# A change to a kernel

A Trainium2 kernel in raw Bass. Each change is traced through the code before it is run; then its result is given, and at the end why.

## The inputs

From the reference program:

~~~python
D_MODEL = 1024
BATCH = 1
SEQ = 256
DEPTH = 2
GDN_HEADS = 8
GDN_DK = 128
GDN_DV = 128
GDN_QK = GDN_HEADS * GDN_DK
GDN_WIDTH = GDN_HEADS * GDN_DV
GDN_CONV_CH = 2 * GDN_QK + GDN_WIDTH
CONV_WIDTH = 5
CHUNK = 64
DIFF_HEADS = 8
DIFF_DH = 64
DIFF_DV = 2 * DIFF_DH
DIFF_QK = DIFF_HEADS * 2 * DIFF_DH
DIFF_WIDTH = DIFF_HEADS * DIFF_DV
Q_BLOCK = 128
ROPE_THETA = 500000.0
ROPE_DIM = DIFF_DH // 4
EPS = 1e-6
_SEG = (GDN_QK, GDN_QK, GDN_WIDTH, 4 * GDN_HEADS, GDN_WIDTH,
        DIFF_QK, DIFF_QK, DIFF_WIDTH, DIFF_WIDTH, D_MODEL, D_MODEL)
N_IN = sum(_SEG)
SPLIT_IDX = tuple(sum(_SEG[:i + 1]) for i in range(len(_SEG) - 1))
DEPTH_2 = 1
MIX_WIDTH = D_MODEL
POOL_WIDTH = MIX_WIDTH // 2
POOL_WINDOWS = (2, 4, 8, 16)
N_POOL_GROUPS = len(POOL_WINDOWS)
POOL_GROUP_DIM = POOL_WIDTH // N_POOL_GROUPS
ATTN_WIDTH = MIX_WIDTH - POOL_WIDTH
HEAD_DIM = 64
N_ATTN_HEADS = ATTN_WIDTH // HEAD_DIM
DILATED_BRANCHES = ((128, 1), (512, 4), (2048, 16))
ATTN_BLOCK = 128
def setup_inputs(seed=0):
    out = dict(first_inputs(seed))
    for name, value in second_inputs(seed + 1).items():
        if name != "x":
            out[name + "_2"] = value
    return out
def setup_inputs(seed=0):
    import zlib
    import numpy as np
    out = dict(_drawn_inputs(seed))
    spreads = {}
    factors = {'diff_subln_w': 3.834,
     'b_router_2': 2.678,
     'b_gate_up_2': 8.0,
     'b_down_2': 8.0,
     'g_ple_2': 7.592}
    for name, (base, spread) in spreads.items():
        noise = np.random.default_rng([zlib.crc32(name.encode()), seed]).standard_normal(out[name].shape)
        drawn = base * np.exp(spread * noise) if base else spread * noise
        out[name] = __import__('jax').numpy.asarray(drawn.astype(out[name].dtype))
    for name, factor in factors.items():
        out[name] = (out[name] * factor).astype(out[name].dtype)
    return out
~~~

## The kernel

This version passes the check below. Parts that the changes do not touch are left out, as marked.

~~~python
import math
from contextlib import ExitStack
import numpy as np
import concourse.bass as bass
from concourse import mybir
F32 = mybir.dt.float32
I32 = mybir.dt.int32
ALU = mybir.AluOpType
ACT = mybir.ActivationFunctionType
AXX = mybir.AxisListType.X
P = 128
S = 256
NT = S // P
D = 1024
KC = D // P
DEPTH = 2
H = 8
PAIRS = 4
NB = 512
CH = 3 * D
CB = CH // P
TAPS = 5
# ... lines 23 to 32 left out
NE = 32
# ... lines 34 to 43 left out
DIFF_SCALE = 64 ** -0.5
C_ID, C_TRI, C_STRICT, C_IOTA, C_LVL = 0, 128, 384, 512, 640
C_M16 = C_LVL + (TOP - 1) * 2 * P
C_BLK = C_M16 + 2 * P
C_ID16 = C_BLK + HALF
C_MISC = C_ID16 + BASE
C_N = C_MISC + 14
V_NORM, V_MIX, V_FFN, V_PLE, V_FIN, V_POOL, V_N = 0, 16, 24, 32, 40, 48, 52
# ... lines 52 to 58 stand in the diff
    i = np.arange(P)[None, :]
    c = np.zeros((P, C_N), np.float32)
    c[:, C_ID:C_ID + P] = j == i
    c[:, C_TRI:C_TRI + P] = j <= i
    c[:, C_TRI + P:C_TRI + 2 * P] = j >= i
    c[:, C_STRICT:C_STRICT + P] = j < i
    c[:, C_IOTA:C_IOTA + P] = i % CAP
    for n in range(TOP - 1):
# ... lines 67 to 102 left out
def block_kernel(nc, a, out):
    ctx = ExitStack()
    with ctx:
        def sb(name, shape, dt=F32):
            return ctx.enter_context(nc.sbuf_tensor(name, shape, dt))
        sems = {}
        def s(name):
            if name not in sems:
# ... lines 111 to 118 stand in the diff
            return next(s(name) for name, signals in ONCE.items() if signal in signals)
        def await_once(eng, signal):
            for name, signals in ONCE.items():
                if signal in signals:
                    eng.wait_ge(s(name), signals.index(signal) + 1)
        class Steps:
            def __init__(self, eng, name):
                self.eng, self.sem, self.base, self.n = eng, s(name), 0, 0
# ... lines 127 to 133 left out
            def link(self, ins):
                self.do(ins)
                self.fence()
# ... lines 137 to 155 left out
        ident = c_main[:, C_ID:C_ID + P]
# ... lines 157 to 194 left out
        def view(at, n):
            return region[:, at:at + n]
# ... lines 197 to 270 left out
        ptok = view(2048, 512).rearrange("p (t c) -> p t c", t=NT)
        pT = view(2560, 512).rearrange("p (k t) -> p k t", k=2)
# ... lines 273 to 283 left out
            return view(at, NT * NE).rearrange("p (t e) -> p t e", t=NT)
        logits, m_gt, m_eq, msk, gates, pre0, pre1, ranks = (te(8128 + 64 * n) for n in range(8))
        top8 = view(8640, 16).rearrange("p (t e) -> p t e", t=NT)
        rt = view(8656, 16)
        gatesT = view(8672, 256)
        rkx = view(8928, 320).rearrange("p (t e) -> p t e", t=NT)
        gx = view(9248, 320).rearrange("p (t e) -> p t e", t=NT)
        rkx_f, gx_f = view(8928, 320), view(9248, 320)
        brow = view(7808, 32)
# ... lines 293 to 298 stand in the diff
        grow_l = view(16768, 1024)
        pb = [ctx.enter_context(nc.psum_tensor(f"bank{n}", [P, NB], F32)) for n in range(8)]
        block = ctx.enter_context(nc.Block())
        LAYER_TILES, seen = [], [0] * SLOTS
        for pos in range(26):
            slot = pos % LAYER_SLOTS
            LAYER_TILES.append((slot, seen[slot]))
            seen[slot] += 1
# ... lines 307 to 334 left out
        lay = "(k p) n -> p k n"
        @block.sync
        def _(sp):
            def load(dst, src, name, **kw):
                sp.dma_start(dst, src, **kw).then_inc(s(name), 16)
            load(c_main[:, C_ID:C_TRI], a["c_main"][:, C_ID:C_TRI], "vec_in")
            load(wk(0)[V_NORM:V_MIX, 0:P], a["norm_w"].rearrange("l (k p) -> (l k) p", p=P), "vec_in")
            for t in range(NT):
                load(x[:, t, :], a["x"][0, t * P:(t + 1) * P, :], "x_in")
            for l in range(DEPTH):
                load(wk(0)[0:TAPS * CB, (1 + l) * P:(2 + l) * P], a["conv_w"][l].rearrange("w (b p) -> (w b) p", p=P), "x_in")
            def gain_rows():
                for row, name in ((V_MIX, "g_mix_2"), (V_FFN, "g_ffn_2"), (V_PLE, "g_ple_2"), (V_FIN, "final_norm_w")):
                    src = a[name] if name != "final_norm_w" else a[name].rearrange("(l n) -> l n", l=1)
                    load(gains[row - V_MIX:row - V_MIX + 8, :], src.rearrange("l (k p) -> (l k) p", p=P), "const_in")
                load(gains[V_POOL - V_MIX:V_N - V_MIX, :], a["pool_scale_2"].rearrange("l (k p) -> (l k) p", p=P), "const_in")
            def wab_in(l, name):
                load(wab[:, l * 256:(l + 1) * 256].rearrange("p (k n) -> p k n", k=KC),
                     a["w_in"][l, :, AB:AB + 4 * H].rearrange(lay, p=P), name)
            read = {}
            def load_tile(dst, src, slot, reader):
                if slot in read:
                    sp.wait_ge(s(read[slot][0]), read[slot][1])
                load(dst, src, f"w_in_slot{slot}")
                read[slot] = reader
            for l in range(DEPTH):
                for pos in range(26):
                    slot = LAYER_TILES[pos][0]
                    load_tile(slot_w(slot), tile_src(l, pos).rearrange(lay, p=P), slot, tile_read(l, pos))
                    if l == 0 and pos == 0:
                        wab_in(0, "wab_in")
                    if l == 0 and pos == 1:
                        load(c_main[:, C_TRI:C_MISC], a["c_main"][:, C_TRI:C_MISC], "const_in")
                        load(rel[0:32, :], a["rel_bias_2"], "const_in")
                        load(bucket, a["c_bucket"], "const_in")
                        gain_rows()
                        wab_in(1, "const_in")
                    if pos == 5:
                        sp.wait_ge(s("gpT_sb"), l + 1)
                        load(rows_scratch, gpT, "rows_stored")
                        sp.wait_ge(s("rows_stored"), 16 * (l + 1))
                        for rows_of, dst, name in ((0, E_all, "g_rows_in"), (4 * H, LT_all, "b_rows_in")):
                            load(dst.rearrange("p h u c -> p (h u c)"),
                                 rows_scratch[rows_of:rows_of + 4 * H, :].rearrange("(o r) c -> o (r c)", o=1).broadcast_to([P, 4 * H * P]), name)
                    if l == 0 and pos == 6:
                        sp.wait_ge(s("bias_rows"), H)
                        for h0, h1 in ((0, 5), (5, H)):
                            load(scratch[h0:h1].rearrange("h p n -> p h n"),
                                 wk(bias_at[h0], h1 - h0).rearrange("p (h n) -> p h n", n=NB), "bias_stored")
            sp.wait_ge(s("z_gated"), 8 * DEPTH)
            load(grow_l, a["final_norm_w"].rearrange("(o n) -> o n", o=1).broadcast_to([P, D]), "fnorm_in")
            for n in range(4):
                c = (n + 1) % 4 * NB
                load_tile(slot_w(MIX_SLOTS[n]), a["w_in_2"][0, :, c:c + NB].rearrange(lay, p=P), MIX_SLOTS[n], ("z2_ps", 2 * (n + 1)))
            read[5] = ("x_added", 4 * DEPTH)
            for n in range(2):
                load_tile(slot_w(MIX_SLOTS[4 + n]), a["w_out_2"][0, :, n * NB:(n + 1) * NB].rearrange(lay, p=P),
                          MIX_SLOTS[4 + n], ("xm_ps", n + 3))
            sp.wait_ge(s("x_added"), 4 * DEPTH)
            load(band, a["c_band"].rearrange("(t p) (g c) -> p t g c", p=P, g=4), "mix_in")
            load(count.rearrange("p (t c) -> p t c", t=NT), a["c_count"].rearrange("(t p) c -> p t c", p=P), "mix_in")
            load(wpool, a["w_pool_2"][0].rearrange("g p c -> p g c"), "mix_in")
            sp.wait_ge(s("bias_stored"), 32)
            sp.wait_ge(s("x_final"), NT)
            for t in range(NT):
                src = bass.AP(scratch.tensor, 255 - t * P, [[NB - 1, P], [P * NB, H], [1, S]])
                load(bias2.rearrange("p (h t k) -> p h t k", h=H, t=NT)[:, :, t, :], src, "mix_in")
            gate_up_src = a["w_gate_up_2"][0].rearrange("e d n -> (e d) n")
            down_src = a["w_down_2"][0].rearrange("e d n -> (e d) n")
            def expert_tile(T, e):
# ... lines 405 to 407 left out
                else:
                    src = down_src[ds(e * D + (j - 4) * 512, 512), :].rearrange("(p k) n -> p (k n)", k=4)
                load(slot_mem(slot), src, f"w_in_slot{slot}")
            for T in range(4):
                sp.wait_ge(s(read[SEQ[T]][0]), read[SEQ[T]][1])
                expert_tile(T, 0)
            await_once(sp, "pooled")
            load(wr, a["w_router_2"][0].rearrange("(k p) e -> p k e", p=P), "ffn_in")
# ... lines 416 to 423 stand in the diff
            load(one_of, a["c_one_of"], "bias_in")
            for T in range(4, 8):
                expert_tile(T, T // 6)
            for T in range(8, 6 * GROUP):
                sp.wait_ge(s("tile_used"), T + 1)
                expert_tile(T, T // 6)
            sp.wait_ge(s("rounds_known"), 1)
            rounds = sp.value_load(rounds_i[0:1, 0:1], min_val=1, max_val=ROUNDS)
            n_groups = sp.snap(rounds * (NE // GROUP))
            with sp.Fori(1, n_groups) as r:
                e = sp.snap(r % (NE // GROUP))
                for T in range(6 * GROUP):
                    sp.wait_ge(s("tile_used"), r * (6 * GROUP) + (T + 1))
                    expert_tile(T, e * GROUP + T // 6)
            n_items = sp.snap(rounds * NE)
            sp.wait_ge(s("tile_used"), n_items * 6 + 1)
            load(slot_mem(SEQ[0])[:, 0:2048].rearrange("p (k n) -> p k n", k=2), a["w_ple_proj_2"][0].rearrange(lay, p=P), f"w_in_slot{SEQ[0]}")
            for n in range(2):
                sp.wait_ge(s("tile_used"), n_items * 6 + (2 + n))
                load(slot_w(SEQ[1 + n]), a["w_ple_gate_2"][0, :, n * NB:(n + 1) * NB].rearrange(lay, p=P), f"w_in_slot{SEQ[1 + n]}")
            sp.wait_ge(s("y_sb"), n_items)
            load(grow_g, a["g_final_2"].rearrange("(o n) -> o n", o=1).broadcast_to([P, D]), "ple_in")
            for u in range(4):
                t, g = divmod(u, 2)
                sp.wait_ge(s("y_final"), u + 1)
                load(out[0][t * P:(t + 1) * P, g * NB:(g + 1) * NB], x[:, t, g * NB:(g + 1) * NB], "stored")
            sp.wait_ge(s("stored"), 16 * 4)
        @block.tensor
        def _(pe):
# ... lines 453 to 456 left out
            def transpose16(src, n, ready=None, bank=0, between=None):
                for t in range(NT):
                    if ready:
                        pe.wait_ge(s(ready[0]), ready[1] + t * ready[2])
                    for kp in range(4):
                        for kk in range(2):
                            last = pe.transpose(pb[bank + kp][:, (2 * kk + t) * P:(2 * kk + t + 1) * P], src(t, 2 * kp + kk), ident)
                        if t == NT - 1:
                            last.then_inc(s("tr_ps"), 1)
                if between:
                    between()
                pe.wait_ge(s("tr_act"), 2 * (n + 1))
                pe.wait_ge(s("tr_dve"), 2 * (n + 1))
            def product(dst, lhs, w, n_k=KC):
                for k in range(n_k):
                    mm = pe.matmul(dst, lhs(k), w(k), start=(k == 0), stop=(k == n_k - 1))
                return mm
# ... lines 474 to 478 left out
            def blk(ap):
                return lambda t, k: ap[:, t, k * P:(k + 1) * P]
            await_once(pe, "ones_set")
            pe.wait_ge(s("vec_in"), 16 * 2)
            pe.transpose(pb[0][:, 0:V_MIX], wk(0)[0:V_MIX, 0:P], ident[0:V_MIX, 0:V_MIX]).then_inc(once("vec_ps"), 1)
            pe.wait_ge(s("x_in"), 16 * (NT + DEPTH))
            for l in range(DEPTH):
                last = pe.transpose(pb[1][:, l * P:l * P + TAPS * CB], wk(0)[0:TAPS * CB, (1 + l) * P:(2 + l) * P],
                                    ident[0:TAPS * CB, 0:TAPS * CB])
            last.then_inc(once("taps_ps"), 1)
            for l in range(DEPTH):
                hb = l * H
                transpose16(blk(x), 3 * l, ("x_added", 4 * l - 2, 2) if l > 0 else None, 4 if l == 0 else 0)
# ... lines 492 to 496 left out
                if l == 0:
                    await_once(pe, "taps_sb")
                else:
                    ab_product()
                for u in range(12):
# ... lines 502 to 505 left out
                    for b in range(2):
                        c = (2 * (u % 2) + b) * P
                        mm = product(pb[u % 4][:, b * S:(b + 1) * S], lambda k: w[:, k, c:c + P], lambda k: hT[:, k, :])
                    mm.then_inc(s("qkv_ps"), 1)
                    if u == 0:
# ... lines 511 to 514 left out
                        for t in range(NT):
                            mm = pe.matmul(pb[4][:, t * P:(t + 1) * P], rr_in[:, t, :], ident, start=True, stop=True)
# ... lines 517 to 533 left out
                    elif l == 0 and u == 3:
                        pe.wait_ge(s("const_in"), 16 * 9)
                        pe.transpose(pb[6][:, 0:V_N - V_MIX], gains, ident[0:V_N - V_MIX, 0:V_N - V_MIX]).then_inc(once("gain_ps"), 1)
                    elif u == 4:
                        pe.wait_ge(s("gp_sb"), l + 1)
                        pe.transpose(pb[5][0:64, P:2 * P], gp, ident).then_inc(s("gpT_ps"), 1)
# ... lines 540 to 553 left out
                for u in range(12):
# ... lines 555 to 561 left out
                    mm = product(pb[u % 4][:, :], lambda k: hT[:, k, t * P:(t + 1) * P], lambda k: w[:, k, :])
# ... lines 563 to 633 left out
                def attention_qk(n):
# ... lines 635 to 639 left out
                    for i, src in enumerate((qb, kb)):
                        for t in range(NT):
                            mm = pe.transpose(pb[4][:, (2 * i + t) * P:(2 * i + t + 1) * P], src[:, t, n * P:(n + 1) * P], ident)
                    mm.then_inc(s("at_qkT_ps"), 1)
                def scores(n):
                    pe.wait_ge(s("at_qkT"), hb + n + 1)
                    if hb + n > 0:
                        pe.wait_ge(s("at_y"), hb + n)
# ... lines 648 to 652 left out
                def kv_rows(n):
                    pe.wait_ge(s("at_qkT"), hb + n + 1)
                    for t in range(NT):
                        pe.transpose(pb[4][:, t * P:(t + 1) * P], head_rows(1, n, t), ident)
                        mm = pe.transpose(pb[4][:, (2 + t) * P:(3 + t) * P], head_rows(2, n, t), ident)
                    mm.then_inc(s("gd_kv_ps"), 1)
                def attention_pT(n):
                    pe.wait_ge(s("at_p"), hb + n + 1)
                    pe.wait_ge(s("gd_vb"), 5 * (hb + n + 1))
                    for kt in range(NT):
                        for t in range(NT):
                            mm = pe.transpose(pb[4][:, (kt * 2 + t) * P:(kt * 2 + t + 1) * P], pm[:, 0, t, kt * P:(kt + 1) * P], ident)
# ... lines 665 to 726 left out
                def feature_pair(bank, w, src, j, b):
                    c = (2 * j + b) * P
                    return product(pb[bank][:, b * S:(b + 1) * S], lambda k: w[:, k, c:c + P], lambda k: src[:, k, :])
# ... lines 730 to 740 left out
                pe.wait_ge(s("at_y"), hb + H)
# ... lines 742 to 749 left out
                transpose16(blk(qb), 3 * l + 2)
# ... lines 751 to 776 left out
            transpose16(blk(x), 6, ("x_added", 4 * DEPTH - 2, 2))
# ... lines 778 to 788 left out
            def turned_qk(i):
# ... lines 790 to 793 left out
                for j in range(4):
                    mm = pe.transpose(pb[4][:, j * P:(j + 1) * P], z2[:, 1 + j // 2, j % 2, i * P:(i + 1) * P], ident)
                mm.then_inc(s("at_qkT_ps"), 1)
# ... lines 797 to 806 left out
            def pair_pT(i):
# ... lines 808 to 810 left out
                for m in range(2):
                    for kt in range(NT):
                        for t in range(NT):
                            c = (kt * 2 + t) * P
                            mm = pe.transpose(pb[(7, 0)[m]][:, c:c + P], p2[i % 2][:, m * 512 + t * S + kt * P:m * 512 + t * S + (kt + 1) * P], ident)
                mm.then_inc(s("at_pT_ps"), 1)
            def pair_out(i):
# ... lines 818 to 821 left out
                else:
                    pe.wait_ge(s("at_y"), n)
                for t in range(NT):
                    for m in range(2):
                        mm = product(pb[1][:, t * P + m * 64:t * P + (m + 1) * 64], lambda kt: aT2[:, m * 4 + kt * 2 + t, :],
                                     lambda kt: z2[:, 3, kt, i * P + m * 64:i * P + (m + 1) * 64], NT)
                mm.then_inc(s("at_o_ps"), 1)
            def turned_out(i):
                pe.wait_ge(s("at_y"), DEPTH * H + i + 1)
                pe.wait_ge(s("at_qkT"), DEPTH * H + PAIRS + i)
                for t in range(NT):
                    mm = pe.transpose(pb[4][:, t * P:(t + 1) * P], bout[:, t * 512 + i * P:t * 512 + (i + 1) * P], ident)
                mm.then_inc(s("at_qkT_ps"), 1)
            def pooling():
# ... lines 836 to 838 left out
                for g in range(4):
                    mm = product(pb[2 + g // 2][:, (g % 2) * S:(g % 2 + 1) * S], lambda t: z2[:, 0, t, g * P:(g + 1) * P],
                                 lambda t: band[:, t, g, :], NT)
                mm.then_inc(once("pool_ps"), 1)
            def pool_mixing():
                await_once(pe, "pooled")
# ... lines 845 to 847 left out
                mm.then_inc(once("pmix_ps"), 1)
            def mix_out(u, parts):
                t, g = divmod(u, 2)
                slot = MIX_SLOTS[4 + g]
                if parts[0] == 0:
                    await_once(pe, "pmixed")
                    if t == 0:
                        pe.wait_ge(s(f"w_in_slot{slot}"), 16 * LOADED[slot])
                    else:
                        pe.wait_ge(s("at_max"), DEPTH * H + PAIRS)
                else:
                    pe.wait_ge(s("at_qkT"), DEPTH * H + PAIRS + parts[-1] - 3)
# ... lines 860 to 887 left out
            pair_pT(2)
            turned_out(0)
            mix_out(2, low)
            pair_out(2)
            turned_out(1)
            mix_out(3, low)
            pair_pT(3)
            turned_out(2)
# ... lines 896 to 901 stand in the diff
            for u in range(4):
                mix_out(u, range(7, 8))
            transpose16(blk(x), 7, ("x_mixed", 2, 2))
            pe.wait_ge(s("ffn_in"), 16 * 3)
# ... lines 906 to 911 stand in the diff
            pe.matmul(pb[1][:, NE:2 * NE], ones[:, :], msk[:, 0, :], start=False, stop=True).then_inc(once("rank_ps"), 1)
            pe.matmul(pb[7][:, 0:NE], ones[:, :], msk[:, 0, :], start=True, stop=False)
            pe.matmul(pb[7][:, 0:NE], ones[:, :], msk[:, 1, :], start=False, stop=True).then_inc(once("count_ps"), 1)
            def gather():
                for t in range(NT):
                    for hf in range(2):
                        mm = pe.matmul(pb[3][hf * 64:(hf + 1) * 64, :], P1[:, t, :], x[:, t, hf * NB:(hf + 1) * NB],
                                       start=(t == 0), stop=(t == 1))
                mm.then_inc(s("gather_ps"), 1)
            def turn_gathered():
                for c in range(4):
                    mm = pe.transpose(pb[3][:, c * P:(c + 1) * P], Xs4[:, c // 2, c % 2, :], ident)
                mm.then_inc(s("XT_ps"), 1)
            def combine():
                for hf in range(2):
                    for t in range(NT):
                        mm = pe.matmul(pb[4 + 2 * t + hf][:, :], CT[hf * 64:(hf + 1) * 64, t, :], ysb[hf * 64:(hf + 1) * 64, :],
                                       start=False, stop=False, skip_group_check=True)
# ... lines 930 to 936 stand in the diff
                mm.then_inc(once("gatesT_ps"), 1)
                await_once(pe, "gatesT")
                for t in range(NT):
                    for g in range(2):
                        pe.matmul(pb[4 + 2 * t + g][:, :], gatesT[0:NE, t * P:(t + 1) * P], biases[0:NE, g * NB:(g + 1) * NB],
                                  start=True, stop=False, skip_group_check=True)
            def expert(r, q):
                i = r * GROUP + q
# ... lines 945 to 950 left out
                pe.wait_ge(s("XT_sb"), i + 1)
# ... lines 952 to 979 left out
                for t in range(NT):
                    mm = pe.transpose(pb[2][:, t * P:(t + 1) * P], Pg[:, t, :], ident)
                mm.then_inc(s("CT_ps"), 1)
                pe.wait_ge(s("act"), i + 1)
                for c in range(4):
                    mm = pe.transpose(pb[0][:, c * P:(c + 1) * P], gm4[:, c, :], ident)
# ... lines 986 to 990 left out
                for j in range(2):
                    wj = weights(4 + j).rearrange("p (k n) -> p k n", k=4)
                    for c in range(4):
                        for hf in range(2):
                            mm = pe.matmul(pb[2][hf * 64:(hf + 1) * 64, :], actT[:, c, j, :], wj[:, c, hf * NB:(hf + 1) * NB],
                                           start=(j == 0 and c == 0), stop=(j == 1 and c == 3))
                    mm.then_inc(s("tile_used"), 1)
            pe.wait_ge(s("onehot"), 1)
# ... lines 999 to 1009 stand in the diff
            n_groups = pe.snap(rounds * (NE // GROUP))
            with pe.Fori(1, n_groups) as r:
                for q in range(GROUP):
                    expert(r, q)
            n_items = pe.snap(rounds * NE)
            per_slot = pe.snap(rounds * (6 * NE // 8))
            def ple_weights(n):
                pe.wait_ge(s(f"w_in_slot{SEQ[n]}"), 16 * (LOADED[SEQ[n]] + 1 + per_slot))
            wp = slot_mem(SEQ[0])[:, 0:2048].rearrange("p (k n) -> p k n", k=2)
            def ple_rows(u):
                t, g = divmod(u, 2)
                product(pb[PLE_BANKS[u]][:, :], lambda k: pT[:, k, t * P:(t + 1) * P],
                        lambda k: wp[:, k, g * NB:(g + 1) * NB], 2).then_inc(s("ple_ps"), 1)
            ple_weights(0)
            ple_rows(0)
# ... lines 1025 to 1034 stand in the diff
                if u >= 4:
                    pe.wait_ge(s("ple_low"), u - 3)
                product(pb[4 + u % 4][:, 0:n], lambda k: hT[:, k, t * P:(t + 1) * P],
                        lambda k: slot_w(SEQ[1 + g])[:, k, c:c + n]).then_inc(s("ple_ps"), 1)
        @block.scalar
        def _(act):
            me = Steps(act, "act_steps")
            in_layer = Steps(act, "act_layer_steps")
            in_head = Steps(act, "act_head_steps")
            in_merge = Steps(act, "act_merge_steps")
            def copies16(n, scale, bank=0):
                for j, kp in enumerate((0, 2)):
                    act.wait_ge(s("tr_ps"), 4 * n + kp + 1)
                    for kk in range(2):
                        k = 2 * kp + kk
                        dst, sc = scale(k)
                        last = act.activation(dst, pb[bank + kp][:, kk * S:(kk + 1) * S], ACT.Copy, scale=sc)
                    last.then_inc(s("tr_act"), 1)
# ... lines 1053 to 1073 left out
            await_once(act, "vec_ps")
            act.activation(vec[:, 0:V_MIX], pb[0][:, 0:V_MIX], ACT.Copy).then_inc(once("vec_sb"), 1)
            await_once(act, "taps_ps")
            act.activation(conv_wT[:, 0:TAPS * CB], pb[1][:, 0:TAPS * CB], ACT.Copy)
            act.activation(conv_wT[:, TAPS * CB:2 * TAPS * CB], pb[1][:, P:P + TAPS * CB], ACT.Copy).then_inc(once("taps_sb"), 1)
            await_once(act, "vec_sb")
# ... lines 1080 to 1084 left out
            await_once(act, "ones_set")
            for l in range(DEPTH):
# ... lines 1087 to 1090 left out
                if l == 0:
                    await_once(act, "lam_sums")
                    act.activation(lam_s, lam_s, ACT.Exp).then_inc(once("lam_exp"), 1)
                    await_once(act, "angles")
                    act.activation(cosb[:, :, :], cosb[:, :, :], ACT.Sin)
                    act.activation(sinb[:, :, :], sinb[:, :, :], ACT.Sin).then_inc(once("sincos"), 1)
# ... lines 1097 to 1099 left out
                for t in range(NT):
                    last = act.activation(ab[:, :, t, :], pb[6][:, t * 32:(t + 1) * 32].rearrange("p (c h) -> p c h", c=4),
                                          ACT.Copy, scale=rstd[:, t:t + 1])
                last.then_inc(s("ab_sb"), 1)
# ... lines 1104 to 1126 left out
                def decay_exp(n):
                    for u in range(4):
                        c = n + u * H
                        last = act.activation(E_all[:, n, u, :], E_all[:, n, u, :], ACT.Relu, bias=gcum[:, c:c + 1], scale=-1.0)
                    last.then_inc(s("gd_diff"), 1)
                    act.wait_ge(s("gd_diff"), hb + n + 1)
                    act.activation(E_all[:, n], E_all[:, n], ACT.Exp, scale=-1.0).then_inc(s("gd_ex"), 1)
                for u in range(12):
                    if l == 0 and u in (7, 8):
                        for h in range(4 * (u - 7), 4 * (u - 6)):
                            act.wait_ge(s("bias_ps"), h + 1)
                            act.activation(wk(bias_at[h]), pb[(4, 7)[h % 2]][:, :], ACT.Copy).then_inc(s("bias_rows"), 1)
                    if l == 0 and u == 4:
                        await_once(act, "gain_ps")
                        act.activation(vec[:, V_MIX:V_N], pb[6][:, 0:V_N - V_MIX], ACT.Copy).then_inc(once("gain_sb"), 1)
# ... lines 1142 to 1153 left out
                for u in range(12):
                    act.wait_ge(s("seg_ps"), l * 12 + u + 1)
                    dst = (qb, kb, vb)[u // 4]
                    act.activation(dst[:, u % 2, (u // 2 % 2) * NB:(u // 2 % 2 + 1) * NB], pb[u % 4][:, :], ACT.Copy,
# ... lines 1158 to 1165 left out
                def level_copy(n, q):
                    act.wait_ge(s("gd_v_ps"), (hb + n) * TOP + q + 1)
                    for h in range(2):
                        rows_of = part(h if q < 2 else 1 - h)
                        cols = 2 * P if q == 1 else P
                        last = act.activation(V64_f[rows_of, 0:cols], pb[h][rows_of, 0:cols], ACT.Copy)
                    last.then_inc(s("gd_vcopy"), 1)
                def uw_copies(n):
                    act.wait_ge(s("gd_uw_ps"), hb + n + 1)
                    act.activation(wT, units(pb[7][:, 0:2 * P]), ACT.Copy).then_inc(s("gd_uw_sb"), 1)
                    act.activation(us, units(pb[2][:, :]), ACT.Copy).then_inc(s("gd_uw_sb"), 1)
                def state_copy(n):
                    act.wait_ge(s("gd_s_ps"), hb + n + 1)
                    act.activation(St, units(pb[7][:, 2 * P:4 * P]), ACT.Copy).then_inc(s("gd_s_sb"), 1)
                def query_state(n):
                    act.wait_ge(s("gd_ws_ps"), hb + n + 1)
                    for d in range(2):
                        c = n + (1 + d) * H
                        last = act.activation(qs[:, d, :], pb[2][:, (2 + d) * P:(3 + d) * P], ACT.Copy, scale=eg[:, c:c + 1])
                    last.then_inc(s("gd_qs"), 1)
# ... lines 1186 to 1192 left out
                def attention_squares(n):
                    act.wait_ge(s("at_o_ps"), hb + n + 1)
                    for t in range(NT):
                        last = act.activation(pm[:, 0, t, 0:P], pb[5][:, t * P:(t + 1) * P], ACT.Square, accum_out=st_d[:, t:t + 1])
                    last.then_inc(s("at_ss"), 1)
# ... lines 1198 to 1201 left out
                def attention_qkT(n):
                    act.wait_ge(s("at_qkT_ps"), hb + n + 1)
                    act.activation(qkTh, pb[4][:, :], ACT.Copy).then_inc(s("at_qkT"), 1)
                def attention_exps(n):
                    act.wait_ge(s("at_max"), hb + n + 1)
                    for m in range(2):
                        for t in range(NT):
                            i = 2 * m + t
                            last = act.activation(pm[:, m, t, :], pb[5 + m][:, t * S:(t + 1) * S], ACT.Exp,
                                                  bias=nmx[:, i:i + 1], scale=DIFF_SCALE, accum_out=ssum[:, i:i + 1])
                    last.then_inc(s("at_exp"), 1)
# ... lines 1213 to 1221 left out
                for n in range(H):
# ... lines 1223 to 1243 left out
                    act.activation(aT, units(pb[4][:, :]), ACT.Copy).then_inc(s("at_pT"), 1)
# ... lines 1245 to 1253 left out
                def gate_exps(g, t):
# ... lines 1255 to 1261 left out
                    for m in range(2):
                        last = act.activation(mg[2 * t + m], mg[2 * t + m], ACT.Exp, scale=-1.0)
                    last.then_inc(s("merge_exp"), 1)
# ... lines 1265 to 1274 left out
            await_once(act, "mix_gain")
# ... lines 1276 to 1284 left out
            for t in range(NT):
                act.activation(r12[:, t:t + 1], rstd2[:, t:t + 1], ACT.Copy, scale=rstd[:, t:t + 1]).then_inc(s("r12"), 1)
            act.wait_ge(s("r12"), NT)
            def z2_copy(i):
                act.wait_ge(s("z2_ps"), i + 1)
                act.activation(z2[:, (i // 2 + 1) % 4, 0, :], pb[i % 4][:, :], ACT.Copy, scale=r12[:, 0:1]).then_inc(s("z2_sb_act"), 1)
            def pair_qk(i):
                act.wait_ge(s("at_qkT_ps"), DEPTH * H + i + 1)
                if i > 0:
                    act.wait_ge(s("at_s_ps"), 2 * (DEPTH * H + i))
                act.activation(qkT2, pb[4][:, :], ACT.Copy).then_inc(s("at_qkT"), 1)
            def pair_exps(i):
                act.wait_ge(s("at_max"), DEPTH * H + i + 1)
                for j in range(4):
                    p_j = p2[i % 2][:, j * S:(j + 1) * S]
                    last = act.activation(p_j, p_j, ACT.Exp, bias=nmx[:, j:j + 1])
                last.then_inc(s("at_exp"), 1)
            def pair_aT(i):
# ... lines 1303 to 1305 left out
                for m in range(2):
                    last = act.activation(aT2[:, 4 * m:4 * m + 4, :], units(pb[(7, 0)[m]][:, :]), ACT.Copy)
                last.then_inc(s("at_pT"), 1)
            def pair_oT(i):
                act.wait_ge(s("at_qkT_ps"), DEPTH * H + PAIRS + i + 1)
                act.activation(mixT[:, 4 + i, :], pb[4][:, 0:S], ACT.Copy).then_inc(s("at_qkT"), 1)
# ... lines 1312 to 1320 left out
            await_once(act, "pool_ps")
            act.activation(pooledT[:, 0:NB], pb[2][:, :], ACT.Copy)
            act.activation(pooledT[:, NB:2 * NB], pb[3][:, :], ACT.Copy).then_inc(once("pooled"), 1)
            await_once(act, "pmix_ps")
            for g in range(4):
                last = act.activation(mixT[:, g, :], pb[2 + g // 2][:, (g % 2) * S:(g % 2 + 1) * S], ACT.Copy,
                                      scale=vec[:, V_POOL + g:V_POOL + g + 1])
            last.then_inc(once("pmixed"), 1)
            pair_exps(2)
            pair_aT(1)
            pair_qk(3)
            pair_exps(3)
            pair_aT(2)
            pair_oT(0)
# ... lines 1335 to 1340 stand in the diff
                me.do(act.activation(x_sq[:, t, :], x[:, t, :], ACT.Square, accum_out=ss[:, t:t + 1]))
            mixed_square(0)
            copies16(7, lambda k: (hT[:, k, :], vec[:, V_FFN + k:V_FFN + k + 1]))
            mixed_square(1)
            me.fence()
            ss_rstd(me)
            await_once(act, "top_neg")
            for t in range(NT):
                last = act.activation(gates[:, t, :], logits[:, t, :], ACT.Exp, bias=rt[:, t:t + 1])
            last.then_inc(once("gate_exp"), 1)
            def gathered(n):
# ... lines 1352 to 1360 stand in the diff
            def results(i):
                act.wait_ge(s("tile_used"), i * 6 + (8 + 6))
                act.activation(ysb, pb[2][:, :], ACT.Copy).then_inc(s("y_sb"), 1)
            sigmoids(0)
            gathered(2)
            await_once(act, "gatesT_ps")
            act.activation(gatesT[0:NE, :], pb[2][0:NE, 0:2 * P], ACT.Copy).then_inc(once("gatesT"), 1)
            results(0)
            act.wait_ge(s("rounds_known"), 1)
            rounds = act.value_load(rounds_i[0:1, 0:1], min_val=1, max_val=ROUNDS)
            n_items = act.snap(rounds * NE)
            with act.Fori(1, n_items) as i:
# ... lines 1373 to 1383 left out
            for u, (t, g, c, n) in enumerate(PLE_UNITS):
                p_u = pl[2 * t + g][:, c:c + n]
                act.wait_ge(s("ple_low"), u + 1)
                me.link(act.activation(p_u, p_u, ACT.Exp, scale=-1.0))
                me.link(act.activation(p_u, p_u, ACT.Ln, bias=one1))
                act.activation(p_u, p_u, ACT.Exp, scale=-1.0).then_inc(s("ple_exp"), 1)
# ... lines 1390 to 1393 left out
        def _(dve):
# ... lines 1395 to 1400 left out
            def copies16(n, scale, bank=0):
                for kp in (1, 3):
                    dve.wait_ge(s("tr_ps"), 4 * n + kp + 1)
                    for kk in range(2):
                        dst, sc = scale(2 * kp + kk)
                        src = pb[bank + kp][:, kk * S:(kk + 1) * S]
                        last = dve.tensor_copy(dst, src) if sc is None else dve.tensor_scalar(dst, src, sc, None, ALU.mult)
                    last.then_inc(s("tr_dve"), 1)
# ... lines 1409 to 1417 left out
            dve.tensor_scalar(ones[:, 0:1], ones[:, 0:1], 1.0, None, ALU.mult).then_inc(once("ones_set"), 1)
            await_once(dve, "ones_set")
            await_once(dve, "vec_sb")
            def angle_rows():
# ... lines 1422 to 1437 left out
                dve.tensor_scalar(sinb[:, :, :], sinb[:, :, :], 1.0, None, ALU.mult).then_inc(once("angles"), 1)
            def lambda_sums():
# ... lines 1440 to 1447 left out
                dve.tensor_scalar(lam_s, lam_s, 1.0, None, ALU.mult).then_inc(once("lam_sums"), 1)
            def lambda_ends():
                await_once(dve, "lam_exp")
# ... lines 1451 to 1455 left out
            for l in range(DEPTH):
# ... lines 1457 to 1463 left out
                if l == 0:
# ... lines 1465 to 1467 left out
                    await_once(dve, "sincos")
# ... lines 1469 to 1511 left out
                if l == 0:
                    await_once(dve, "taps_sb")
# ... lines 1514 to 1516 left out
                for u in range(12):
# ... lines 1518 to 1534 left out
                    elif l == 0 and u == 6:
                        await_once(dve, "gain_sb")
                        dve.tensor_tensor(vec[:, V_MIX:V_MIX + KC], vec[:, V_MIX:V_MIX + KC], vec[:, V_FIN:V_FIN + KC], ALU.mult).then_inc(once("mix_gain"), 1)
# ... lines 1538 to 1699 left out
                def attention_y(n):
# ... lines 1701 to 1704 left out
                    ins.then_inc(s("at_y"), 1)
# ... lines 1706 to 1730 left out
                def gate(us, n):
                    dve.wait_ge(s("gd_y"), n)
                    dve.wait_ge(s("z_sb"), n)
                    dve.wait_ge(s("at_y"), n)
# ... lines 1735 to 1810 left out
            await_once(dve, "mix_gain")
# ... lines 1812 to 1834 left out
            def pair_y(i):
# ... lines 1836 to 1845 left out
                ins.then_inc(s("at_y"), 1)
# ... lines 1847 to 1855 left out
            for i in range(PAIRS):
                pair_y(i)
                if i + 2 < PAIRS:
# ... lines 1859 to 1868 left out
            r2 = Steps(dve, "dve_router_steps")
            await_once(dve, "logits_ps")
            dve.wait_ge(s("rstd"), DEPTH + 2)
            for t in range(NT):
                r2.do(dve.scalar_tensor_tensor(logits[:, t, :], pb[0][:, t * NE:(t + 1) * NE], rstd[:, t:t + 1], brow, ALU.mult, ALU.add))
            r2.fence()
            for t in range(NT):
                r2.do(dve.max(top8[:, t, :], logits[:, t, :]))
            r2.fence()
            dve.tensor_scalar(rt[:, 0:2].unsqueeze(2), top8[:, :, 0:1], -1.0, None, ALU.mult).then_inc(once("top_neg"), 1)
            for t in range(NT):
                r2.do(dve.tensor_scalar(m_gt[:, t, :], logits[:, t, :], top8[:, t, 3:4], None, ALU.is_gt))
                r2.do(dve.tensor_scalar(m_eq[:, t, :], logits[:, t, :], top8[:, t, 3:4], None, ALU.is_equal))
            r2.fence()
            r2.link(dve.tensor_reduce(rt[:, 2:4], m_gt, AXX, ALU.add))
            r2.link(dve.tensor_scalar(rt[:, 4:6], rt[:, 2:4], -1.0, float(TOPK), ALU.mult, ALU.add))
            for t in range(NT):
                r2.do(dve.tensor_tensor_scan(pre0[:, t, :], ones[:, 0:NE], m_eq[:, t, :], 0.0, ALU.mult, ALU.add))
            r2.fence()
            for t in range(NT):
                r2.do(dve.scalar_tensor_tensor(msk[:, t, :], pre0[:, t, :], rt[:, 4 + t:5 + t], m_eq[:, t, :], ALU.is_le, ALU.mult))
            r2.fence()
            dve.tensor_tensor(msk, msk, m_gt, ALU.add).then_inc(once("mask_sb"), 1)
            await_once(dve, "mask_sb")
            await_once(dve, "gate_exp")
            r2.link(dve.tensor_tensor(gates, gates, msk, ALU.mult))
            r2.link(dve.tensor_reduce(rt[:, 6:8], gates, AXX, ALU.add))
            r2.link(dve.reciprocal(rt[:, 8:10], rt[:, 6:8]))
            await_once(dve, "rank_ps")
            r2.link(dve.scalar_tensor_tensor(ranks, pb[1][:, 0:2 * NE].rearrange("p (t e) -> p t e", t=NT), 1.0, msk, ALU.add, ALU.mult))
            r2.link(dve.tensor_scalar(rkx[:, :, 0:NE], ranks, -1.0, None, ALU.add))
# ... lines 1900 to 1904 left out
            ins.then_inc(once("gates_sb"), 1)
            dve.wait_ge(s("bias_in"), 16 * 4)
            dve.tensor_scalar(chosen, ones[:, 0:CAP], one_of[:, 0:1], None, ALU.mult).then_inc(s("chosen"), 1)
            await_once(dve, "gates_sb")
            for r in range(ROUNDS + 1):
                if r > 0:
                    r2.do(dve.tensor_scalar(rkx[:, :, r * NE:(r + 1) * NE], ranks, -1.0 - CAP * r, None, ALU.add))
                r2.do(dve.tensor_copy(gx[:, :, r * NE:(r + 1) * NE], gates))
            r2.fence()
            await_once(dve, "count_ps")
            r2.link(dve.tensor_reduce(rt[:, 10:11], pb[7][:, 0:NE], AXX, ALU.max))
            r2.link(dve.tensor_scalar(rt[:, 11:12], rt[:, 10:11], float(CAP), 1.0, ALU.is_gt, ALU.add))
            for r in range(2, ROUNDS):
                r2.link(dve.scalar_tensor_tensor(rt[:, 11:12], rt[:, 10:11], float(CAP * r), rt[:, 11:12], ALU.is_gt, ALU.add))
            dve.tensor_copy(rounds_i[:, :], rt[:, 11:12]).then_inc(s("rounds_known"), 1)
            def turned(n):
                dve.wait_ge(s("XT_ps"), n)
                dve.tensor_tensor(XT, pb[3][:, :].rearrange("p (c h t) -> p c h t", c=4, h=2),
                                  gX.unsqueeze(3).broadcast_to([P, 4, 2, CAP]), ALU.mult).then_inc(s("XT_sb"), 1)
# ... lines 1924 to 1926 left out
            n_items = dve.snap(rounds * NE)
            NX = (ROUNDS + 1) * NE
            with dve.Fori(0, n_items) as i:
# ... lines 1930 to 1952 left out
            dve.wait_ge(s("combined"), n_items)
# ... lines 1954 to 1957 left out
            copies16(8, lambda k: (hT[:, k, :], vec[:, V_PLE + k:V_PLE + k + 1]), 4)
            def gate_low(u):
                t, g, c, n = PLE_UNITS[u]
                dve.wait_ge(s("ple_ps"), 4 + u + 1)
                dve.tensor_scalar(pl[2 * t + g][:, c:c + n], pb[4 + u % 4][:, 0:n], rstd[:, t:t + 1], -40.0, ALU.mult, ALU.max).then_inc(s("ple_low"), 1)
            def last_norm(t):
                dve.wait_ge(s("x_ple"), (2, 5)[t])
                dve.wait_ge(s("rstd"), DEPTH + 4 + t)
# ... lines 1966 to 1972 stand in the diff
                if u + 1 < len(PLE_UNITS):
# ... lines 1974 to 1980 stand in the diff
                    last_norm(0)
            last_norm(1)
        @block.gpsimd
        def _(pool):
            for l in range(DEPTH):
                hb = l * H
                pool.wait_ge(s("b_rows_in"), 16 * (l + 1))
                for n in range(H):
# ... lines 1989 to 2014 left out
            pool.wait_ge(s("at_y"), DEPTH * H)
_INS = ["x", "positions", "norm_w", "w_in", "conv_w", "a_log", "dt_bias", "gdn_norm_w", "diff_lambda", "diff_subln_w",
        "w_pa", "w_pb", "w_out", "final_norm_w", "p_2", "g_mix_2", "w_in_2", "w_pool_2", "pool_scale_2", "rel_bias_2",
        "w_out_2", "g_ffn_2", "w_router_2", "b_router_2", "w_gate_up_2", "b_gate_up_2", "w_down_2", "b_down_2",
        "g_ple_2", "w_ple_gate_2", "w_ple_proj_2", "g_final_2"]
# ... lines 2020 to 2031 left out
~~~

## The check

Each version is built for the chip and then run in the instruction-level simulator with its race detector on. The run must end, and the outputs must be finite and agree with the reference within bounds. A version can fail by a data race, a semaphore race, a deadlock, NaN or inf, wrong values, a read of memory that it has not written, or a refusal by the build. The simulator fills memory that was never written with NaN and refuses most reads of bytes that still belong to an earlier tile. The race detector takes semaphore waits and drains, with what follows from them, as order. Queue order serves between TensorE's matmuls and transposes, except in the row-tile case below; on another engine it does not order a compute instruction's write after an earlier compute instruction's read, whatever the distance. It also counts as data races, when nothing orders them, two engines on one PSUM bank and 32-partition quadrant, reads included; two matmuls from different row tiles of one tiling mode into one bank and quadrant; and two Pool instructions in which different Q7 cores both read or both write the same 16 partitions, the cores being counted from each operand's start partition. A wait on an engine's compute instruction covers its earlier compute instructions. Most reads of SBUF or PSUM bytes last written under another tensor's name are refused, padding included.

## Change 1, to the kernel above

~~~diff
--- before.py
+++ after.py
@@ -52,7 +52,7 @@
 GRAM_UNITS = (1, 3, 4, 6)
 GATE_BANKS = ((4, 6), (5, 7))
 MIX_BANKS = (2, 3, 5, 6)
-PLE_BANKS = (0, 1, 3, 2)
+PLE_BANKS = (0, 1)
 PLE_UNITS = ((0, 0, 0, 512), (0, 1, 0, 512), (1, 0, 0, 512), (1, 1, 0, 256), (1, 1, 256, 256))
 def shape_constants():
     j = np.arange(P)[:, None]
@@ -111,8 +111,8 @@
                 sems[name] = ctx.enter_context(nc.semaphore(name))
             return sems[name]
         ONCE = {
-            "pe_once": ("vec_ps", "taps_ps", "gain_ps", "pool_ps", "pmix_ps", "logits_ps", "rank_ps", "count_ps", "pT_ps", "gatesT_ps"),
-            "act_once": ("vec_sb", "taps_sb", "lam_exp", "sincos", "gain_sb", "pooled", "pmixed", "gate_exp", "pT_sb", "gatesT"),
+            "pe_once": ("vec_ps", "taps_ps", "gain_ps", "pool_ps", "pmix_ps", "pT_ps", "logits_ps", "rank_ps", "count_ps", "gatesT_ps"),
+            "act_once": ("vec_sb", "taps_sb", "lam_exp", "sincos", "gain_sb", "pooled", "pmixed", "pT_sb", "gate_exp", "ple_sb", "gatesT"),
             "dve_once": ("ones_set", "lam_sums", "angles", "mix_gain", "top_neg", "mask_sb", "gates_sb"),
         }
         def once(signal):
@@ -293,6 +293,8 @@
         gX_rows = view(7840, KC)
         gX = gX_rows.rearrange("p (h c) -> p c h", h=2)
         biases = view(9600, 1024)
+        wp_early = view(4608, 2048).rearrange("p (k n) -> p k n", k=2)
+        ple_late = [view(10624, NB), view(2048, NB)]
         pl = [view(3072 + n * NB, NB) for n in range(4)]
         xn3 = view(0, 2048).rearrange("p (t c) -> p t c", t=NT)
         grow_g = view(5120, 1024)
@@ -416,8 +418,11 @@
             load(brow, a["b_router_2"].broadcast_to([P, NE]), "ffn_in")
             sp.dma_start(gX_rows.rearrange("p (j k) -> p j k", k=2), a["g_ffn_2"][0].rearrange("(j p k) -> p j k", p=P, k=2),
                          allow_slow_non_contiguous=True).then_inc(s("ffn_in"), 16)
+            sp.wait_ge(s("at_qkT_ps"), DEPTH * H + PAIRS)
+            load(ptok, a["p_2"][0, 0].rearrange("(t p) c -> p t c", p=P), "ple_in")
+            sp.wait_ge(s("at_y"), DEPTH * H + PAIRS)
+            load(wp_early, a["w_ple_proj_2"][0].rearrange(lay, p=P), "ple_in")
             sp.wait_ge(s("x_mixed"), 4)
-            load(ptok, a["p_2"][0, 0].rearrange("(t p) c -> p t c", p=P), "ple_in")
             load(biases[0:NE, :], a["b_down_2"][0], "bias_in")
             for g in range(2):
                 load(biases[NE * (g + 1):NE * (g + 2), :], a["b_gate_up_2"][0, :, g * D:(g + 1) * D], "bias_in")
@@ -896,6 +901,11 @@
             mix_out(0, range(4, 7))
             pair_out(3)
             mix_out(1, range(4, 7))
+            pe.wait_ge(s("ple_in"), 16)
+            for t in range(NT):
+                for k in range(2):
+                    mm = pe.transpose(pb[7][:, k * S + t * P:k * S + (t + 1) * P], ptok[:, t, k * P:(k + 1) * P], ident)
+            mm.then_inc(once("pT_ps"), 1)
             mix_out(2, range(4, 7))
             turned_out(3)
             mix_out(3, range(4, 7))
@@ -906,6 +916,10 @@
             for t in range(NT):
                 mm = narrow(pb[0][:, t * NE:(t + 1) * NE], lambda k: hT[:, k, t * P:(t + 1) * P], lambda k: wr[:, k, :])
             mm.then_inc(once("logits_ps"), 1)
+            await_once(pe, "pT_sb")
+            pe.wait_ge(s("ple_in"), 32)
+            for g in range(2):
+                product(pb[5 + g][:, :], lambda k: pT[:, k, P:2 * P], lambda k: wp_early[:, k, g * NB:(g + 1) * NB], 2).then_inc(s("ple_ps"), 1)
             await_once(pe, "mask_sb")
             pe.matmul(pb[1][:, 0:NE], strict, msk[:, 0, :], start=True, stop=True).then_inc(s("tile_used"), len(SEQ))
             pe.matmul(pb[1][:, NE:2 * NE], strict, msk[:, 1, :], start=True, stop=False)
@@ -930,7 +944,7 @@
                 mm.then_inc(s("combined"), 1)
             def down_biases():
                 await_once(pe, "gates_sb")
-                await_once(pe, "pT_sb")
+                await_once(pe, "ple_sb")
                 pe.wait_ge(s("rounds_known"), 1)
                 for t in range(NT):
                     mm = pe.transpose(pb[2][0:NE, t * P:(t + 1) * P], gates[:, t, :], ident)
@@ -999,11 +1013,6 @@
             gather()
             pe.wait_ge(s("X_sb"), 1)
             turn_gathered()
-            pe.wait_ge(s("ple_in"), 16)
-            for t in range(NT):
-                for k in range(2):
-                    mm = pe.transpose(pb[2][:, k * S + t * P:k * S + (t + 1) * P], ptok[:, t, k * P:(k + 1) * P], ident)
-            mm.then_inc(once("pT_ps"), 1)
             for q in range(GROUP):
                 expert(0, q)
             rounds = pe.value_load(rounds_i[0:1, 0:1], min_val=1, max_val=ROUNDS)
@@ -1025,10 +1034,8 @@
             pe.wait_ge(s("y_sb"), n_items)
             combine()
             ple_rows(1)
-            pe.wait_ge(s("XT_sb"), n_items + 1)
-            ple_rows(2)
             pe.wait_ge(s("x_moe"), 4)
-            transpose16(blk(x), 8, None, 4, lambda: ple_rows(3))
+            transpose16(blk(x), 8, None, 4)
             for u, (t, g, c, n) in enumerate(PLE_UNITS):
                 if u < 2:
                     ple_weights(1 + g)
@@ -1335,6 +1342,8 @@
             pair_oT(1)
             pair_aT(3)
             pair_oT(2)
+            await_once(act, "pT_ps")
+            act.activation(pT, pb[7][:, :].rearrange("p (k t) -> p k t", k=2), ACT.Copy).then_inc(once("pT_sb"), 1)
             pair_oT(3)
             def mixed_square(t):
                 act.wait_ge(s("x_mixed"), 2 * (t + 1))
@@ -1352,9 +1361,11 @@
                 act.wait_ge(s("gather_ps"), n)
                 act.activation(Xs, pb[3][:, :], ACT.Copy).then_inc(s("X_sb"), 1)
             act.preload_act_table_set("sigmoid_and_others")
+            act.wait_ge(s("ple_ps"), 2)
+            for g in range(2):
+                last = act.activation(ple_late[g], pb[5 + g][:, :], ACT.Copy)
+            last.then_inc(once("ple_sb"), 1)
             gathered(1)
-            await_once(act, "pT_ps")
-            act.activation(pT, pb[2][:, :].rearrange("p (k t) -> p k t", k=2), ACT.Copy).then_inc(once("pT_sb"), 1)
             def sigmoids(i):
                 act.wait_ge(s("g_clamped"), i + 1)
                 act.activation(sg, gm, ACT.Sigmoid, scale=1.702).then_inc(s("sig"), 1)
@@ -1966,7 +1977,7 @@
                 for g in range(2):
                     xs = x[:, t, g * NB:(g + 1) * NB]
                     dve.scalar_tensor_tensor(xs, xs, rstd[:, t:t + 1], grow_g[:, g * NB:(g + 1) * NB], ALU.mult, ALU.mult).then_inc(s("y_final"), 1)
-            dve.wait_ge(s("ple_in"), 16 * 2)
+            dve.wait_ge(s("ple_in"), 16 * 3)
             dve.wait_ge(s("rstd"), DEPTH + 3)
             gate_low(0)
             for u, (t, g, c, n) in enumerate(PLE_UNITS):
@@ -1974,7 +1985,7 @@
                     gate_low(u + 1)
                 p_u = pl[2 * t + g][:, c:c + n]
                 dve.wait_ge(s("ple_exp"), u + 1)
-                r2.link(dve.tensor_tensor(p_u, p_u, pb[PLE_BANKS[2 * t + g]][:, c:c + n], ALU.mult))
+                r2.link(dve.tensor_tensor(p_u, p_u, (pb[PLE_BANKS[g]] if t == 0 else ple_late[g])[:, c:c + n], ALU.mult))
                 xs = x[:, t, g * NB + c:g * NB + c + n]
                 dve.tensor_tensor(xs, xs, p_u, ALU.add).then_inc(s("x_ple"), 1)
                 if u == 2:
~~~

### Trace

**Step 1. The hunks in order.**
- `PLE_BANKS` shrinks to (0, 1).
- `ONCE`: `pT_ps` moves before `logits_ps`. `pT_sb` moves before `gate_exp`. `ple_sb` is new, between `gate_exp` and `gatesT`.
- New views: `wp_early` at region columns 4608..6656, and `ple_late` at 10624..11136 and 2048..2560.
- SP: the `ptok` load now follows `at_qkT_ps` ≥ 20. A new load of `wp_early` follows `at_y` ≥ 20. Both increment `ple_in`.
- PE: the `pT` transposes move between `mix_out(1, ...)` and `mix_out(2, ...)`, into bank 7, behind `ple_in` ≥ 16.
- PE: two products for t = 1 go into banks 5 and 6 after `logits_ps`, with waits on `pT_sb` and `ple_in` ≥ 32.
- PE: `down_biases` waits for `ple_sb`. The old transposes go, and so do `ple_rows(2)` and `ple_rows(3)`.
- ACT: the copy of bank 7 to `pT` comes before `pair_oT(3)`. The copies of banks 5 and 6 to `ple_late` come before `gathered(1)`.
- DVE: the `ple_in` wait becomes 48, and t = 1 reads `ple_late[g]`.

**Step 2. Once signals.** PE issues `pool_ps`, `pmix_ps`, `pT_ps` (6th), `logits_ps` (7th), `rank_ps` (8th), `count_ps` (9th), `gatesT_ps` (10th), the order of the tuple. ACT issues `pooled`, `pmixed`, `pT_sb` (8th), `gate_exp` (9th), `ple_sb` (10th), `gatesT` (11th). The copy for `pT_sb` stands before `mixed_square(0)`, and `ple_sb` comes after `last.then_inc(once("gate_exp"), 1)`. Both lists match the issue order.

**Step 3. `ple_ps`.** Two early products give 1 and 2, `ple_rows(0)` gives 3, `ple_rows(1)` gives 4. `gate_low(0)` waits for 4 + 0 + 1 = 5, the first gate unit. ACT's wait for 2 is met by the early pair alone, since PE increments them in its own order. The totals hold.

**Step 4. Bank 7.** Can the new transposes hit an earlier reader? `pair_pT(3)` writes banks 7 and 0, and ACT's `pair_aT(3)` reads them, giving `at_pT`. `pair_out(3)` consumes `aT2`. Its wait stands among left-out lines, but the product needs `aT2`, so the ACT read must precede it. The new transposes follow. The next writer of bank 7 is the `count_ps` matmul, after `await_once(pe, "pT_sb")`, which covers ACT's read. Bank 7 is safe on those lines.

**Step 5. Banks 5 and 6.** `MIX_BANKS` holds 5 and 6 for t = 1, read on the way to `x_mixed`. `transpose16(blk(x), 7, ("x_mixed", 2, 2))` waits for 2 and then 4 before `logits_ps`. The products come later. `down_biases` writes banks 4 to 7 after `await_once(pe, "ple_sb")`, which follows both copies. No overlap remains there.

**Step 6. Removed waits.** PE loses `XT_sb` ≥ n_items + 1, which guarded bank 3 for `ple_rows(2)`. Bank 3 is no longer written by that tail. `between` had `ple_rows(3)` on bank 2; that also goes. `transpose16(blk(x), 8, None, 4)` keeps `x_moe` ≥ 4.

**Step 7. SBUF spans.** `ptok` 2048..2560 is read by PE before `pT_ps`. ACT writes `ple_late[1]` there after `ple_ps` ≥ 2, which follows those transposes on PE. `wp_early` 4608..6656 overlaps `grow_g` 5120..6144 and `pl[3]` 4608..5120. The load of `grow_g` follows `y_sb` = n_items, far behind the early products. What sat in 2048..3072, 4608..6656 and 10624..11136 before, and whether expert buffers reuse them, is in left-out lines, so nothing is charged.

**Step 8. Can SP reach the `ptok` load?** PE now stops at `ple_in` ≥ 16 before finishing the mix. SP first waits `s(read[SEQ[T]][0])` for four slots. Were one of them `MIX_SLOTS[4 + n]`, its reader is `("xm_ps", n + 3)`, and its increment could lie past PE's stop. `SEQ` and `MIX_SLOTS[4:]` are not printed, so this stays open and no failure is taken from it. `pooled` comes from ACT before the stop. For `at_qkT_ps`, `turned_qk(3)` gives 20 ahead of `turned_out(0)`, matching `pair_qk(3)` before `pair_oT(0)` on ACT.

**Step 9. The `ple_in` wait at 16.** Which increments can meet it? The SP lines are:
`load(ptok, ...)`, `sp.wait_ge(s("at_y"), DEPTH * H + PAIRS)`, `load(wp_early, ...)`. Both add 16 to `ple_in`. For the wait to mean `ptok`, the second load must start after PE's wait, or after SP has seen the first load complete. SP does not wait on `ple_in` at all.

Does `at_y` ≥ 20 bring that order? The 20th increment comes from `pair_y(3)` on DVE, which consumes `pair_out(3)`. PE's order is `pair_out(3)`, `mix_out(1, range(4, 7))`, `pe.wait_ge(s("ple_in"), 16)`. So the event that releases `wp_early` lies before PE's wait. While PE runs the six-product stretch of `mix_out(1)` pieces, or stands at the wait, DVE can finish `pair_y(3)`, and SP can issue `wp_early`. `turned_out(3)`, which itself waits for `at_y` 20, comes after PE's wait but signals nothing that SP waits for here.

**Step 10. Could queue order on SP cure it?** The Trainium skill's DMA page says completion is not FIFO per issuing engine, and that with two DMAs in flight on one semaphore a wait for 16·(k+1) can pass before DMA k has landed, the later DMA's early engine completions filling the count. It asks for one semaphore per in-flight slot. `ptok` is 128 partitions by 2 × 256 columns, and `wp_early` is 128 partitions by 2 × 1024. Some engines may post for `wp_early` while another still owes `ptok`. Value 16 can therefore be a mixture, and the transposes may read part of `ptok` too early.

**Step 11. The old arrangement and the other waits.** Before, the second `ple_in` load was `grow_g`, after `y_sb` ≥ n_items, which follows PE's wait on 16. That order is lost. The wait for 32 is clean: `grow_g` comes only after `y_sb`, and 32 needs both early loads. The wait for 48 needs all three. Only the 16 is ambiguous.

**Step 12. Weighing.** The ambiguous wait is unordered by printed lines, so it does not depend on unseen code. A data race on `ptok` is its consequence, but the wait is met before the read. Left-out region users and the slot order are lesser, unproven risks. The forecast is a semaphore race on `ple_in`, at PE's wait for 16.

Verdict before the run: it fails with a semaphore race (chance of passing: 14 in 100).

### Result

The version failed with a semaphore race.

~~~text
SemaphoreRace: SP (I-217) increments semaphore 130:ple_in from 16 to 32 and is not ordered after PE (I-4380)'s wait for it >= 16, which can be met by SP (I-215) (incremented it to 16) and also by this update: on hardware the wait may pass after either.
~~~

## Trying a fix

Step 9 found this fault. PE (I-4380) is the wait `pe.wait_ge(s("ple_in"), 16)`, SP (I-215) is the `ptok` load, and SP (I-217) is the `wp_early` load, which takes 130:ple_in from 16 to 32. A wait on SP between the two loads supplies the missing order.

~~~diff
--- before.py
+++ after.py
@@ -422,4 +422,5 @@
             load(ptok, a["p_2"][0, 0].rearrange("(t p) c -> p t c", p=P), "ple_in")
             sp.wait_ge(s("at_y"), DEPTH * H + PAIRS)
+            sp.wait_ge(s("ple_in"), 16)
             load(wp_early, a["w_ple_proj_2"][0].rearrange(lay, p=P), "ple_in")
             sp.wait_ge(s("x_mixed"), 4)
~~~

The `wp_early` increment is now ordered after the `ptok` increment that PE's wait for 16 counts, so 16 means `ptok` alone. The totals 16, 32 and 48 stay. The new wait needs only a load already issued, so it adds no cycle. The remaining risk is a hidden fault: earlier readers of columns 2048..2560, 4608..6656 and 10624..11136, or of bank 7, stand partly in left-out lines. That risk is real but smaller than the chance that the rest holds. Chance of passing: 82 in 100.

The patched version passed the check.

The run confirms that the check accepts SP's wait for `ple_in` ≥ 16 before `load(wp_early, ...)`, and that nothing behind the first fault fails; the patched version was not run on a chip. The patch cures the fault and keeps the whole change. It gives up the overlap of the two loads: SP also holds its later loads until `ptok` has landed. The risks named for left-out lines did not show in the check.

## Why change 1 failed

An increment that a wait for at least a count did not count is safe when it is ordered after the wait, or after the increments that the wait counted. SP's release through `at_y` gave neither. Before the change, the second `ple_in` load was `grow_g`, issued after `y_sb` ≥ `n_items`, which lies after PE's wait. The patched version supplies the second kind of order.

A chip can be harmed by the unpatched order, as step 10 derives: PE could transpose `ptok` while part of it is still stale.

The trace in hindsight. The forecast before the run was right. Step 9 decided it, and its second alternative, that SP has seen the first load complete, is the order that the patched version supplies. Step 10 gave the chip mechanism, and step 11 named the order that was lost. Step 9 has one detail that the printed call does not bear out, "the six-product stretch": `mix_out(1, range(4, 7))` names three parts, 4, 5 and 6. Its claim that `pair_y(3)` consumes `pair_out(3)` rests partly on left-out lines, as do steps 4, 5 and 7. Step 8's doubt about `SEQ` and the stop at `ple_in`, and step 7's about reused columns, were settled for the check by the patched version, which keeps those loads and buffers and passed.

To carry over. When a change adds or moves a DMA load onto a semaphore with an intermediate wait, check that the later load's increment is ordered after that wait, or after the increments that the wait counts; otherwise 16 need not identify the first load. Issuing the later load only after the issuing engine has waited for the earlier one's full count gives the second order. The run here shows that the check accepts it, and it also keeps the two loads from mixing on a chip.
